# Reordering of the start phase (modulation matmuls, first norm, first projections), a later start for the ridden modulation weights, and a longer pause in the dt stage

A Trainium2 kernel in Tile, reviewed for correctness before it was run.

## The reference

~~~python
import jax
import jax.numpy as jnp
from jax import lax
import numpy as np
D_MODEL = 2048
BATCH = 1
SEQ = 256
DEPTH = 1
GRID_W = 64
CTX_LEN = 256
EPS = 1e-6
N_MOD = 6
GLA_HEADS = 4
GLA_DK = D_MODEL // 2
GLA_DV = D_MODEL
GLA_HK = GLA_DK // GLA_HEADS
GLA_HV = GLA_DV // GLA_HEADS
GLA_RANK = 16
GLA_NORMALIZER = 16.0
GLA_CHUNK = 64
SSD_DI = 2 * D_MODEL
SSD_HEADDIM = 64
SSD_HEADS = SSD_DI // SSD_HEADDIM
SSD_GROUPS = 8
SSD_HPG = SSD_HEADS // SSD_GROUPS
SSD_STATE = 128
SSD_CONV = 3
SSD_CHUNK = 128
SSD_CONV_CH = SSD_DI + 2 * SSD_GROUPS * SSD_STATE
PEER_HEADS = 8
PEER_NKEYS = 128
PEER_EXPERTS = PEER_NKEYS * PEER_NKEYS
PEER_DKEY = 256
PEER_TOPK = 16
PEER_BLOCK = 128
IN_SIZES = (GLA_DK, GLA_DK, GLA_DV, GLA_DV, GLA_RANK, GLA_RANK,
            SSD_DI, SSD_CONV_CH, SSD_HEADS, SSD_HEADS, 2 * D_MODEL)
IN_COLS = sum(IN_SIZES)
IN_SPLITS = [int(s) for s in np.cumsum(IN_SIZES)[:-1]]
kernel_name = 'hybrid_gla_ssd_peer_prefix_block'
def rmsnorm(x, w):
    xf = x.astype(jnp.float32)
    y = xf * lax.rsqrt(jnp.mean(xf * xf, axis=-1, keepdims=True) + EPS)
    return (y * w.astype(jnp.float32)).astype(x.dtype)
def modulate(h, shift, scale):
    return h * (1.0 + scale) + shift
def _chunks(t, size):
    b, l = t.shape[:2]
    return jnp.moveaxis(t.reshape(b, l // size, size, *t.shape[2:]), 1, 0)
def _unchunk(t):
    t = jnp.moveaxis(t, 0, 1)
    return t.reshape(t.shape[0], t.shape[1] * t.shape[2], *t.shape[3:])
def _flip(t):
    return jnp.flip(t, axis=1)
def gla_scan(q, k, v, g, s0):
    mask = jnp.tril(jnp.ones((GLA_CHUNK, GLA_CHUNK), dtype=bool))
    def step(s, inp):
        qc, kc, vc, gc = inp
        b = jnp.cumsum(gc, axis=1)
        b_last = b[:, -1]
        qd = qc * jnp.exp(b)
        kd = kc * jnp.exp(-b)
        a = jnp.where(mask, jnp.einsum('bihk,bjhk->bhij', qd, kd), 0.0)
        o = jnp.einsum('bhij,bjhv->bihv', a, vc) + jnp.einsum('bihk,bhkv->bihv', qd, s)
        kt = kc * jnp.exp(b_last[:, None] - b)
        s = s * jnp.exp(b_last)[..., None] + jnp.einsum('bjhk,bjhv->bhkv', kt, vc)
        return s, o
    s, o = lax.scan(step, s0, (_chunks(q, GLA_CHUNK), _chunks(k, GLA_CHUNK),
                               _chunks(v, GLA_CHUNK), _chunks(g, GLA_CHUNK)))
    return _unchunk(o), s
def ssd_scan(xs, dt, a, bm, cm, s0):
    mask = jnp.tril(jnp.ones((SSD_CHUNK, SSD_CHUNK), dtype=bool))
    def step(s, inp):
        xc, dtc, bc, cc = inp
        cum = jnp.cumsum(dtc * a, axis=1)
        cum_t = jnp.moveaxis(cum, 1, -1)
        seg = cum_t[..., :, None] - cum_t[..., None, :]
        decay = jnp.exp(jnp.where(mask, seg, -jnp.inf))
        cb = jnp.einsum('bign,bjgn->bgij', cc, bc)
        xdt = xc * dtc[..., None]
        y = jnp.einsum('bghij,bjghp->bighp', cb[:, :, None] * decay, xdt)
        y = y + jnp.einsum('bign,bghnp->bighp', cc, s) * jnp.exp(cum)[..., None]
        c_last = cum[:, -1]
        w = jnp.exp(c_last[:, None] - cum)[..., None] * xdt
        s = s * jnp.exp(c_last)[..., None, None] + jnp.einsum('bjgn,bjghp->bghnp', bc, w)
        return s, y
    s, y = lax.scan(step, s0, (_chunks(xs, SSD_CHUNK), _chunks(dt, SSD_CHUNK),
                               _chunks(bm, SSD_CHUNK), _chunks(cm, SSD_CHUNK)))
    return _unchunk(y), s
def dwconv2d(t, rows, w, b):
    bn, l, ch = t.shape
    img = t.reshape(bn, rows, l // rows, ch)
    y = lax.conv_general_dilated(
        img, w.reshape(SSD_CONV, SSD_CONV, 1, ch).astype(t.dtype), (1, 1), 'SAME',
        dimension_numbers=('NHWC', 'HWIO', 'NHWC'), feature_group_count=ch)
    return y.reshape(bn, l, ch) + b
def branch_core(h, rows, p, init):
    bn, l, _ = h.shape
    f32 = jnp.float32
    (q, k, v, r, lr_f, lr_b, z, xbc, dt_f, dt_b, gl) = jnp.split(h @ p['w_in'], IN_SPLITS, axis=-1)
    qh = q.reshape(bn, l, GLA_HEADS, GLA_HK).astype(f32) * GLA_HK ** -0.5
    kh = k.reshape(bn, l, GLA_HEADS, GLA_HK).astype(f32)
    vh = v.reshape(bn, l, GLA_HEADS, GLA_HV).astype(f32)
    def log_decay(lr, w2, b2):
        logit = (lr @ w2 + b2).astype(f32)
        return (jax.nn.log_sigmoid(logit) / GLA_NORMALIZER).reshape(bn, l, GLA_HEADS, GLA_HK)
    g_f = log_decay(lr_f, p['w_lr2_f'], p['b_lr_f'])
    g_b = log_decay(lr_b, p['w_lr2_b'], p['b_lr_b'])
    xbc = jax.nn.silu(dwconv2d(xbc, rows, p['conv_w'], p['conv_b']))
    xs, bm, cm = jnp.split(xbc, [SSD_DI, SSD_DI + SSD_GROUPS * SSD_STATE], axis=-1)
    xs = xs.reshape(bn, l, SSD_GROUPS, SSD_HPG, SSD_HEADDIM).astype(f32)
    bm = bm.reshape(bn, l, SSD_GROUPS, SSD_STATE).astype(f32)
    cm = cm.reshape(bn, l, SSD_GROUPS, SSD_STATE).astype(f32)
    def dt_act(dt, bias):
        return jax.nn.softplus((dt + bias).astype(f32)).reshape(bn, l, SSD_GROUPS, SSD_HPG)
    dtf = dt_act(dt_f, p['dt_bias_f'])
    dtb = dt_act(dt_b, p['dt_bias_b'])
    a_f = -jnp.exp(p['a_log_f'].astype(f32)).reshape(SSD_GROUPS, SSD_HPG)
    a_b = -jnp.exp(p['a_log_b'].astype(f32)).reshape(SSD_GROUPS, SSD_HPG)
    if init is None:
        zg = jnp.zeros((bn, GLA_HEADS, GLA_HK, GLA_HV), f32)
        zs = jnp.zeros((bn, SSD_GROUPS, SSD_HPG, SSD_STATE, SSD_HEADDIM), f32)
        init = (zg, zg, zs, zs)
    s_gf, s_gb, s_sf, s_sb = init
    o_f, s_gf = gla_scan(qh, kh, vh, g_f, s_gf)
    o_b, s_gb = gla_scan(_flip(qh), _flip(kh), _flip(vh), _flip(g_b), s_gb)
    o_gla = o_f + _flip(o_b)
    y_f, s_sf = ssd_scan(xs, dtf, a_f, bm, cm, s_sf)
    y_b, s_sb = ssd_scan(_flip(xs), _flip(dtb), a_b, _flip(bm), _flip(cm), s_sb)
    d = p['d_skip'].astype(f32).reshape(SSD_GROUPS, SSD_HPG)[..., None]
    y_ssd = y_f + _flip(y_b) + d * xs
    return (o_gla, r, y_ssd, z, gl), (s_gf, s_gb, s_sf, s_sb)
def branch_out(pieces, p):
    o_gla, r, y_ssd, z, gl = pieces
    bn, l = r.shape[:2]
    dtype = r.dtype
    f32 = jnp.float32
    o = o_gla * lax.rsqrt(jnp.mean(o_gla * o_gla, axis=-1, keepdims=True) + EPS)
    o = (o * p['gla_norm_w'].astype(f32)).reshape(bn, l, GLA_DV) * jax.nn.silu(r.astype(f32))
    y_a = o.astype(dtype) @ p['w_gla_out']
    y = y_ssd.reshape(bn, l, SSD_DI) * jax.nn.silu(z.astype(f32))
    y = y.reshape(bn, l, SSD_GROUPS, SSD_DI // SSD_GROUPS)
    y = y * lax.rsqrt(jnp.mean(y * y, axis=-1, keepdims=True) + EPS)
    y = y.reshape(bn, l, SSD_DI) * p['ssd_norm_w'].astype(f32)
    y_b = y.astype(dtype) @ p['w_ssd_out']
    ga, gb = jnp.split(jax.nn.sigmoid(gl + p['b_gate']), 2, axis=-1)
    return (ga * y_a + gb * y_b) @ p['w_o']
def peer(h, w_q, sub_keys, u, v):
    bn, l, d = h.shape
    t = h.reshape(-1, d)
    n_tok = t.shape[0]
    q = (t @ w_q).astype(jnp.float32).reshape(n_tok, PEER_HEADS, 2, PEER_DKEY // 2)
    s = jnp.einsum('thpd,hpkd->thpk', q, sub_keys.astype(jnp.float32))
    sv, si = lax.top_k(s, PEER_TOPK)
    cand = sv[:, :, 0, :, None] + sv[:, :, 1, None, :]
    cv, ci = lax.top_k(cand.reshape(n_tok, PEER_HEADS, PEER_TOPK * PEER_TOPK), PEER_TOPK)
    i1 = jnp.take_along_axis(si[:, :, 0], ci // PEER_TOPK, axis=-1)
    i2 = jnp.take_along_axis(si[:, :, 1], ci % PEER_TOPK, axis=-1)
    idx = i1 * PEER_NKEYS + i2
    gate = jax.nn.softmax(cv, axis=-1)
    nb = n_tok // PEER_BLOCK
    def block(args):
        tb, ib, gb = args
        ue = jnp.take(u, ib, axis=0)
        act = jax.nn.gelu(jnp.einsum('td,thkd->thk', tb, ue).astype(jnp.float32), approximate=False)
        ve = jnp.take(v, ib, axis=0)
        return jnp.einsum('thk,thkd->td', (act * gb).astype(tb.dtype), ve)
    y = lax.map(block, (t.reshape(nb, PEER_BLOCK, d),
                        idx.reshape(nb, PEER_BLOCK, PEER_HEADS, PEER_TOPK),
                        gate.reshape(nb, PEER_BLOCK, PEER_HEADS, PEER_TOPK)))
    return y.reshape(bn, l, d)
def setup_inputs(seed: int = 0) -> dict:
    key = jax.random.key(seed)
    ks = iter(jax.random.split(key, 40))
    f32 = jnp.float32
    def nrm(shape, scale):
        return jax.random.normal(next(ks), shape, f32) * scale
    def dt_bias(shape):
        dt = jnp.exp(jax.random.uniform(next(ks), shape, f32, float(np.log(1e-3)), float(np.log(1e-1))))
        return dt + jnp.log(-jnp.expm1(-dt))
    def a_log(shape):
        return jnp.log(jax.random.uniform(next(ks), shape, f32, 1.0, 16.0))
    D = D_MODEL
    return {
        'x': nrm((BATCH, SEQ, D), 1.0),
        'c': nrm((BATCH, D), 1.0),
        'ctx': nrm((BATCH, CTX_LEN, D), 1.0),
        'c_ctx': nrm((D,), 1.0),
        'w_ada': nrm((DEPTH, D, N_MOD * D), 0.5 * D ** -0.5),
        'b_ada': nrm((DEPTH, N_MOD * D), 0.01),
        'norm1_w': 1.0 + nrm((DEPTH, D), 0.01),
        'w_in': nrm((DEPTH, D, IN_COLS), D ** -0.5),
        'b_gate': nrm((DEPTH, 2 * D), 0.01),
        'w_lr2_f': nrm((DEPTH, GLA_RANK, GLA_DK), GLA_RANK ** -0.5),
        'b_lr_f': nrm((DEPTH, GLA_DK), 0.01),
        'w_lr2_b': nrm((DEPTH, GLA_RANK, GLA_DK), GLA_RANK ** -0.5),
        'b_lr_b': nrm((DEPTH, GLA_DK), 0.01),
        'gla_norm_w': 1.0 + nrm((DEPTH, GLA_HV), 0.01),
        'w_gla_out': nrm((DEPTH, GLA_DV, D), GLA_DV ** -0.5),
        'conv_w': nrm((DEPTH, SSD_CONV, SSD_CONV, SSD_CONV_CH), 1.0 / SSD_CONV),
        'conv_b': nrm((DEPTH, SSD_CONV_CH), 0.01),
        'a_log_f': a_log((DEPTH, SSD_HEADS)),
        'a_log_b': a_log((DEPTH, SSD_HEADS)),
        'dt_bias_f': dt_bias((DEPTH, SSD_HEADS)),
        'dt_bias_b': dt_bias((DEPTH, SSD_HEADS)),
        'd_skip': 1.0 + nrm((DEPTH, SSD_HEADS), 0.01),
        'ssd_norm_w': 1.0 + nrm((DEPTH, SSD_DI), 0.01),
        'w_ssd_out': nrm((DEPTH, SSD_DI, D), SSD_DI ** -0.5),
        'w_o': nrm((DEPTH, D, D), D ** -0.5),
        'norm2_w': 1.0 + nrm((DEPTH, D), 0.01),
        'peer_wq': nrm((DEPTH, D, PEER_HEADS * PEER_DKEY), D ** -0.5),
        'peer_keys': nrm((DEPTH, PEER_HEADS, 2, PEER_NKEYS, PEER_DKEY // 2), (PEER_DKEY // 2) ** -0.5),
        'peer_u': nrm((DEPTH, PEER_EXPERTS, D), D ** -0.5),
        'peer_v': nrm((DEPTH, PEER_EXPERTS, D), PEER_HEADS ** -0.5),
        'final_norm_w': 1.0 + nrm((D,), 0.01),
    }
def reference(x, c, ctx, c_ctx, w_ada, b_ada, norm1_w, w_in, b_gate, w_lr2_f, b_lr_f,
              w_lr2_b, b_lr_b, gla_norm_w, w_gla_out, conv_w, conv_b, a_log_f, a_log_b,
              dt_bias_f, dt_bias_b, d_skip, ssd_norm_w, w_ssd_out, w_o, norm2_w,
              peer_wq, peer_keys, peer_u, peer_v, final_norm_w):
    rows = x.shape[1] // GRID_W
    for layer in range(DEPTH):
        p = {
            'w_in': w_in[layer], 'b_gate': b_gate[layer],
            'w_lr2_f': w_lr2_f[layer], 'b_lr_f': b_lr_f[layer],
            'w_lr2_b': w_lr2_b[layer], 'b_lr_b': b_lr_b[layer],
            'gla_norm_w': gla_norm_w[layer], 'w_gla_out': w_gla_out[layer],
            'conv_w': conv_w[layer], 'conv_b': conv_b[layer],
            'a_log_f': a_log_f[layer], 'a_log_b': a_log_b[layer],
            'dt_bias_f': dt_bias_f[layer], 'dt_bias_b': dt_bias_b[layer],
            'd_skip': d_skip[layer], 'ssd_norm_w': ssd_norm_w[layer],
            'w_ssd_out': w_ssd_out[layer], 'w_o': w_o[layer],
        }
        mod_x = jnp.split((jax.nn.silu(c) @ w_ada[layer] + b_ada[layer])[:, None, :], N_MOD, axis=-1)
        mod_c = jnp.split((jax.nn.silu(c_ctx) @ w_ada[layer] + b_ada[layer])[None, None, :], N_MOD, axis=-1)
        hc = modulate(rmsnorm(ctx, norm1_w[layer]), mod_c[0], mod_c[1])
        hx = modulate(rmsnorm(x, norm1_w[layer]), mod_x[0], mod_x[1])
        core_c, ctx_states = branch_core(hc, 1, p, None)
        core_x, _ = branch_core(hx, rows, p, ctx_states)
        x = x + mod_x[2] * branch_out(core_x, p)
        hx2 = modulate(rmsnorm(x, norm2_w[layer]), mod_x[3], mod_x[4])
        x = x + mod_x[5] * peer(hx2, peer_wq[layer], peer_keys[layer], peer_u[layer], peer_v[layer])
        if layer < DEPTH - 1:
            ctx = ctx + mod_c[2] * branch_out(core_c, p)
            hc2 = modulate(rmsnorm(ctx, norm2_w[layer]), mod_c[3], mod_c[4])
            ctx = ctx + mod_c[5] * peer(hc2, peer_wq[layer], peer_keys[layer], peer_u[layer], peer_v[layer])
    return rmsnorm(x, final_norm_w)
_first_inputs = setup_inputs
def setup_inputs(seed=0):
    import zlib
    import numpy as np
    out = dict(_first_inputs(seed))
    spreads = {}
    factors = {}
    for name, (base, spread) in spreads.items():
        noise = np.random.default_rng([zlib.crc32(name.encode()), seed]).standard_normal(out[name].shape)
        drawn = base * np.exp(spread * noise) if base else spread * noise
        out[name] = jnp.asarray(drawn.astype(out[name].dtype))
    for name, factor in factors.items():
        out[name] = (out[name] * factor).astype(out[name].dtype)
    return out
_narrow_inputs = setup_inputs
def setup_inputs(seed=0):
    out = dict(_narrow_inputs(seed))
    wider = {'ctx': 3.24,
     'c_ctx': 4.79,
     'b_ada': 5.64,
     'norm1_w': 12.0,
     'b_gate': 12.0,
     'w_lr2_f': 4.46,
     'b_lr_f': 12.0,
     'w_lr2_b': 4.87,
     'b_lr_b': 12.0,
     'gla_norm_w': 12.0,
     'conv_b': 12.0,
     'd_skip': 12.0,
     'ssd_norm_w': 12.0,
     'norm2_w': 10.76,
     'final_norm_w': 6.22}
    for name, times in wider.items():
        mean = out[name].mean()
        out[name] = (mean + times * (out[name] - mean)).astype(out[name].dtype)
    return out
_drawn_inputs = setup_inputs
def setup_inputs(seed=0):
    import zlib
    import numpy as np
    out = dict(_drawn_inputs(seed))
    spreads = {}
    factors = {'b_gate': 5.229,
     'b_lr_f': 8.0,
     'b_lr_b': 8.0,
     'gla_norm_w': 3.7,
     'd_skip': 28.107,
     'a_log_f': 16.197,
     'a_log_b': 27.52,
     'dt_bias_f': 17.469,
     'dt_bias_b': 27.624,
     'ssd_norm_w': 2.772,
     'norm2_w': 2.858}
    for name, (base, spread) in spreads.items():
        noise = np.random.default_rng([zlib.crc32(name.encode()), seed]).standard_normal(out[name].shape)
        drawn = base * np.exp(spread * noise) if base else spread * noise
        out[name] = jnp.asarray(drawn.astype(out[name].dtype))
    for name, factor in factors.items():
        out[name] = (out[name] * factor).astype(out[name].dtype)
    return out
~~~

## The kernel before

This version passed the check below.

Parts that the change does not touch are left out, as marked.

~~~python
from collections import deque
from contextlib import ExitStack
import numpy as np
import concourse.bass as bass
import concourse.tile as tile
from concourse import mybir
from concourse._compat import with_exitstack
F32 = mybir.dt.float32
F32R = mybir.dt.float32r
U32 = mybir.dt.uint32
AF = mybir.ActivationFunctionType
OP = mybir.AluOpType
AX = mybir.AxisListType
PSUM = bass.MemoryType.PSUM
DRAM = bass.MemoryType.DRAM
P = 128
D = 2048
T = 256
KT = D // P
EPS = 1e-6
NLE = "natural_log_exp_and_others"
BACK = 14
class Stream:
    def __init__(self, nc, pool, loads, splits):
        self.nc, self.pool, self.loads, self.splits = nc, pool, loads, splits
        self.plan, self.raw, self.done = [], {}, {}
        self.cur = self.nd = self.ns = 0
        self.limit = self.side = None
        self.rides, self.aboard, self.nr = [], deque(), 0
    def _load(self, i):
        t = self.pool.tile([P, 1024], F32, name="raw", tag="raw", bufs=self.loads - self.splits)
        self.nc.sync.dma_start(t, self.plan[i])
        self.raw[i] = t
    def _split(self, i):
        t = self.raw.pop(i)
        hi = self.pool.tile([P, 1024], F32R, name="hi", tag="hi", bufs=self.splits + 1)
        lo = self.pool.tile([P, 1024], F32R, name="lo", tag="lo", bufs=self.splits + 1)
# ... lines 38 to 40 left out
    def board(self):
        n = 2 if self.side else 1
        while self.nr < len(self.rides) and len(self.aboard) + n <= (7 if self.side else 3):
            for _ in range(n):
                if not self.side:
                    t = self.pool.tile([P, 512], F32, name="ride", tag="ride", bufs=4)
                elif self.nr % 7 > 1:
                    t = self.side[0].tile([P, 1024], F32, name="raw0", tag="raw0", bufs=5)
                else:
                    t = self.side[1].tile([P, 1024], F32, name="s4", tag="s4", bufs=5)
                self.nc.sync.dma_start(t, self.rides[self.nr])
                self.aboard.append(t)
                self.nr += 1
    def alight(self):
        return [self.aboard.popleft() for _ in range(2)]
    def ahead(self):
        n = len(self.plan) if self.limit is None else self.limit
        while self.nd < min(n, self.cur + self.loads):
            self._load(self.nd)
            self.nd += 1
        while self.ns < min(n, self.cur + self.splits):
            self._split(self.ns)
            self.ns += 1
    def get(self):
        self.cur += 1
        self.ahead()
        return self.done.pop(self.cur - 1)
class Pairs(list):
    def __getitem__(self, at):
        p, k, tok = at
        return list.__getitem__(self, k // 2)[p, k % 2, tok]
@with_exitstack
def hybrid_block_kernel(ctx, tc, A, out):
# ... lines 74 to 76 left out
    consts = ctx.enter_context(tc.tile_pool(name="consts", bufs=1))
    streams = ctx.enter_context(tc.tile_pool(name="streams", bufs=1))
    dram = ctx.enter_context(tc.tile_pool(name="dram", bufs=1, space=DRAM))
    psum = ctx.enter_context(tc.tile_pool(name="psum", bufs=1, space=PSUM))
    st = Stream(nc, streams, 6, 3)
    def mmbank(shape=(P, 512)):
        return psum.tile(list(shape), F32, name="mm", tag="mm", bufs=4)
    def scbank(shape=(P, 512)):
        return psum.tile(list(shape), F32, name="sc", tag="sc", bufs=3)
    def cload(name, shape):
        t = consts.tile(list(shape), F32, name=name)
# ... lines 88 to 91 left out
    W = A["w_f"]
    Q0, K0, R0, Z0, X0, B0, C0, G0 = 0, 8, 16, 32, 64, 96, 104, 112
    FILL = 4
# ... lines 95 to 105 left out
    def unit_chunks(u):
        k, a, b = u
        first, n = {"k": (K0 + 2 * a + b, 1), "q": (Q0 + 2 * a, 2), "r": (R0 + 4 * a, 4), "xs": (X0 + 4 * a + b, 1),
                    "B": (B0 + a, 1), "C": (C0 + a, 1), "z": (Z0 + 4 * a + 2 * b, 2), "gl": (G0 + 2 * a, 2),
                    "v": (0, 0)}[k]
        if k == "v":
            return sum((v_chunks(a, q) for q in range(4)), [])
        if k == "k" and a < 2:
            return [W[first, 1]]
        return sum((f_chunks(W, first + i) for i in range(n)), [])
    START = []
    for c in range(10):
        todo = [("v", c - 2, 0), ("ld", c - 2, 0), ("v", c - 2, 1), ("ld", c - 2, 1)] if c > 1 else []
        if 4 < c < 9:
            todo.append(("k", c - 5, 0))
        for i in range(8):
            if c < 8 and i % 2:
                START.append(("ada", c, i // 2))
            if i == 3 and 0 < c < 9:
                START.append(("h", c - 1, 0))
            if todo:
                START.append(todo.pop(0))
    plan = []
    for k, a, b in START:
        if k == "ada":
            st.rides += [A["w_ada0"][a, 2 * b + i] for i in range(2)]
        elif k == "v" and b == 0:
            plan.append(A["w_v"][0, a])
        elif k == "ld" and b == 0 and a % 2 == 0:
            plan.append(A["w_ld"][a // 2])
        elif k == "k":
            plan.append(W[K0 + a, 0])
    st.limit = len(plan)
    ride = [A["w_ada1"][b, i] for b in range(15) for i in range(16)]
    start_rides = len(st.rides)
    st.rides += ride
    for u in units:
        plan += unit_chunks(u)
    assert len(plan) - st.limit >= len(ride)
    for f in range(16):
        plan += f_chunks(A["w_ga"], f)
# ... lines 147 to 151 left out
    QORD = [(j, e, h) for h in range(2) for j in range(2) for e in range(2)]
    QORD += [(j, e, h) for j in range(2, 8) for e in range(2) for h in range(2)]
    plan += [A["w_q"][2 * j + e, h] for j, e, h in QORD]
    NB = 32
    for b in range(NB + BACK):
        for i in range(4):
            if b < NB:
                plan += f_chunks(A["u"], 4 * b + i)
            if b >= BACK:
                plan += [A["v"][b - BACK, 2 * i + j] for j in range(2)]
    st.plan = plan
    es_h = ExitStack()
    hpool = es_h.enter_context(tc.tile_pool(name="hh", bufs=1))
    Hhi = hpool.tile([P, KT, 512], F32R, name="Hhi")
    Hlo = hpool.tile([P, KT, 512], F32R, name="Hlo")
    es_w = ExitStack()
    w4 = es_w.enter_context(tc.tile_pool(name="w4", bufs=1, reuse_waits="tile"))
    es_x = ExitStack()
    xp = es_x.enter_context(tc.tile_pool(name="xp", bufs=1))
    xc = xp.tile([P, KT, 512], F32, name="xc")
    cc = cload("cc", [P, KT, 2])
    for i in range(4):
        nc.sync.dma_start(xc[:, 4 * i:4 * i + 4], A["xc"][:, 4 * i:4 * i + 4])
    st.side = (xp, w4)
    st.board()
    st.ahead()
    jp = xp.tile([P, P], F32, name="jp")
    nc.gpsimd.iota(jp, pattern=[[1, P]], base=0, channel_multiplier=-1, allow_small_or_imprecise_dtypes=True)
    ident = consts.tile([P, P], F32, name="ident")
    nc.vector.tensor_scalar(ident, jp, 0.0, None, op0=OP.is_equal)
    sel2 = consts.tile([P, 2], F32, name="sel2")
    nc.vector.tensor_reduce(sel2, ident.rearrange("p (j m) -> p m j", m=32)[:, 0:2, :], axis=AX.X, op=OP.add)
    ones = consts.tile([P, P], F32, name="ones")
    nc.vector.memset(ones, 1.0)
    eps = consts.tile([P, 1], F32, name="eps")
    nc.vector.memset(eps, EPS)
    maskF = consts.tile([P, P], F32, name="maskF")
    nc.vector.tensor_scalar(maskF, jp, 0.0, None, op0=OP.is_ge)
    maskB = consts.tile([P, P], F32, name="maskB")
    nc.vector.tensor_scalar(maskB, jp, 0.0, None, op0=OP.is_le)
    selF, selB = (m.bitcast(U32)[:, None, :].to_broadcast([P, 2, P]) for m in (maskF, maskB))
    b_ada = cload("b_ada", [P, 96])
    nw1 = cload("nw1", [P, KT])
# ... lines 195 to 204 left out
    mods = consts.tile([P, 2, 96], F32, name="mods")
    cS = consts.tile([P, KT, 32], F32, name="cS")
# ... lines 207 to 209 left out
    adb = psum.tile([P, 512], F32, name="ad")
    def ada_piece(i, raws=None):
        raws = [r.rearrange("p (k n) -> p k n", k=2) for r in (raws or st.alight())]
        for g in range(4):
            mm_(adb[32 * g:32 * g + 32, :], cS[:, 4 * i + g, :], raws[g // 2][:, g % 2, :], start=i == 0, stop=i == 3,
                tile_position=(0, 32 * g), skip_group_check=True)
    def ada_out(b):
        sb = ada_sb()
# ... lines 218 to 221 left out
        for t in range(4):
            mm_(p2[:, t], sb[:, t * P:(t + 1) * P], sel2, start=True, stop=True)
        yield
        if b < 8:
            dst, bias = (v.rearrange("p m (s n) -> p s m n", s=2)[:, :, :, 2 * b:2 * b + 2]
                         for v in (mods[:, :, 0:32], b_ada[:, None, 0:32].to_broadcast([P, 2, 32])))
            nc.vector.tensor_add(dst, p2.rearrange("p (s n) m -> p s m n", s=2), bias)
        else:
            n = 4 * b
            nc.vector.tensor_add(mods[:, :, n:n + 4], p2.rearrange("p t m -> p m t"),
                                 b_ada[:, None, n:n + 4].to_broadcast([P, 2, 4]))
        ended.add(("ada", b))
        yield
    s1 = xp.tile([P, 2, KT], F32, name="s1")
    rs1 = xp.tile([P, 512], F32, name="rs1")
    def norm1():
        pst = scbank()
        for i in range(4):
            sq = [xp.tile([P, 512], F32, name="sq1", tag="sq1", bufs=3) for _ in range(2)]
            for j in range(4):
                nc.scalar.activation(sq[min(j, 1)], xc[:, 4 * i + j], AF.Square)
                if j:
                    nc.vector.tensor_add(sq[0], sq[0], sq[1])
            mm_(pst, ones, sq[0], start=i == 0, stop=i == 3)
            yield
        nc.scalar.activation(rs1, pst, AF.Ln, bias=eps, scale=1.0 / D)
        nc.scalar.activation(rs1, rs1, AF.Exp, scale=-0.5)
        for c in range(8):
            q = slice(2 * c, 2 * c + 2)
            nc.vector.tensor_mul(xc[:, q], xc[:, q], rs1[:, None, :].to_broadcast([P, 2, 512]))
            yield
    def h_pair(c):
        q = slice(2 * c, 2 * c + 2)
        nc.vector.scalar_tensor_tensor(s1[:, :, q], mods[:, :, 16 + 2 * c:18 + 2 * c], 1.0,
                                       nw1[:, None, q].to_broadcast([P, 2, 2]), op0=OP.add, op1=OP.mult)
        for k in (2 * c, 2 * c + 1):
            for m in range(2):
                s = slice(256 * m, 256 * m + 256)
                nc.vector.tensor_scalar(xc[:, k, s], xc[:, k, s], s1[:, m, k:k + 1], mods[:, m, k:k + 1],
                                        op0=OP.mult, op1=OP.add)
            nc.scalar.activation(Hhi[:, k], xc[:, k], AF.Copy)
        for k in (2 * c, 2 * c + 1):
            nc.vector.tensor_sub(Hlo[:, k], xc[:, k], Hhi[:, k].bitcast(F32))
    def mm3(ps, W2, h0, n, hi, lo, tok, start, stop):
        Whi, Wlo = (w.rearrange("p (k f) -> p k f", f=P) for w in W2)
        for j in range(n):
            k = h0 + j
            mm_(ps, Whi[:, j, :], hi[:, k, tok], start=start and j == 0, stop=False)
            mm_(ps, Whi[:, j, :], lo[:, k, tok], start=False, stop=False)
            mm_(ps, Wlo[:, j, :], hi[:, k, tok], start=False, stop=stop and j == n - 1)
    def v_part(pv, W2, k, j):
        Whi, Wlo = W2
        for tb in range(4):
            tok = slice(P * tb, P * tb + P)
            mm_(pv[tb], Hhi[:, k, tok], Whi[:, j, :], start=k == 0, stop=False)
            mm_(pv[tb], Hhi[:, k, tok], Wlo[:, j, :], start=False, stop=False)
            mm_(pv[tb], Hlo[:, k, tok], Whi[:, j, :], start=False, stop=k == KT - 1)
    def v_weights():
        return [w.rearrange("p (k f) -> p k f", k=2) for w in st.get()]
    bg, later, ended = [], [], set()
    ticks = 0
    ride_n, ride_sum = 0, None
    def step():
        todo = later[:]
        later.clear()
        for g in list(bg):
            if next(g, "end") == "end":
                bg.remove(g)
        for f in todo:
            f()
    def tick(riding=True):
        nonlocal ticks
        step()
        ticks += 1
        st.board()
        if riding and st.aboard and ride_n < 240:
            ride_piece()
    def ride_piece():
        nonlocal ride_n, ride_sum
        b, k = divmod(ride_n, KT)
        t = st.aboard.popleft()
        if k == 0:
            nc.vector.tensor_scalar(t, t, cS[:, k, 0:1], None, op0=OP.mult)
        else:
            nc.vector.scalar_tensor_tensor(t, t, cS[:, k, 0:1], ride_sum, op0=OP.mult, op1=OP.add)
        ride_sum = t
        ride_n += 1
        if k == KT - 1:
            bg.insert(0, ride_out(b, t))
    def ride_out(b, sums):
# ... lines 312 to 314 left out
        for j in range(t):
            mm_(p2[:, j:j + 1], sums[:, j * P:(j + 1) * P], ones[:, 0:1], start=True, stop=True)
        yield
        nc.vector.tensor_add(mods[:, 0, n:n + t], p2, b_ada[:, n:n + t])
        yield
    def drain():
        while bg or later:
            step()
    XT, CT = slice(0, 256), slice(0, 512)
    pv0 = [mmbank() for _ in range(4)]
    n1 = norm1()
    ada_sb = lambda: w4.tile([P, 512], F32, name="s4", tag="s4", bufs=5)
    plr = pdt = None
    Kt = {a: w4.tile([P, 2, 512], F32, name="s4", tag="s4", bufs=5) for a in range(2)}
    for k, a, b in START:
        if k == "ada":
            ada_piece(b)
            if st.nr < start_rides:
                st.board()
            if b == 3:
                bg.append(ada_out(a))
            next(n1, None)
            next(n1, None)
        elif k == "h":
            while ("ada", a) not in ended:
                step()
            h_pair(a)
        elif k == "v":
            if b == 0:
                wv = v_weights()
            v_part(pv0, wv, 2 * a + b, b)
        elif k == "ld":
            kt = 2 * a + b
            if kt == 0:
                plr, pdt = scbank(), scbank()
            if kt % 4 == 0:
                ld = [w.rearrange("p (w k f) -> p w k f", w=2, f=P) for w in st.get()]
            for w, pp in enumerate((plr, pdt)):
                Whi, Wlo = (t[:, w, kt % 4] for t in ld)
                mm_(pp, Whi, Hhi[:, kt, CT], start=kt == 0, stop=False)
                mm_(pp, Whi, Hlo[:, kt, CT], start=False, stop=False)
                mm_(pp, Wlo, Hhi[:, kt, CT], start=False, stop=kt == KT - 1)
        else:
            pk = scbank()
            mm3(pk, st.get(), 0, 8, Hhi, Hlo, CT, True, True)
            later.append(lambda a=a, pk=pk: nc.scalar.activation(Kt[a // 2][:, a % 2], pk, AF.Copy))
        step()
    es_x.close()
    wk = es_w.enter_context(tc.tile_pool(name="wk", bufs=1, reuse_waits="tile"))
    st.limit = st.side = None
    st.ahead()
    st.board()
    SZ = {"s1": 256, "s2": 512, "s4": 1024}
    NBUF = {"s1": 10, "s2": 22, "s4": 5}
    def wt(tag, shape, dtype=F32):
        assert int(np.prod(shape[1:])) <= SZ[tag]
        return (w4 if tag == "s4" else wk).tile(list(shape), dtype, name=tag, tag=tag, bufs=NBUF[tag])
    lrS = wk.tile([P, 512], F32R, name="lrS")
    nc.scalar.activation(lrS, plr, AF.Copy)
    nc.vector.tensor_sub(lrS[64:96], plr[64:96], lrS[64:96].bitcast(F32))
    o_d = dram.tile([P, KT, T], F32, name="o_d")
    y_d = dram.tile([P, 32, T], F32, name="y_d")
    g_d = dram.tile([P, 32, T], F32, name="g_d")
    cum_d = dram.tile([P, T], F32, name="cum_d")
    dec_d = dram.tile([P, 1], F32, name="dec_d")
    x1_d = dram.tile([P, KT, T], F32, name="x1_d")
    S = 1.0 / 16.0
    Df = wk.tile([P, 2, P], F32, name="Df")
    Db = wk.tile([P, 2, P], F32, name="Db")
# ... lines 384 to 395 left out
    def decay(hd):
# ... lines 397 to 404 left out
        def one(d, k):
            pl = scbank()
            mm_(pl, w2[:, d, k * P:(k + 1) * P], lrS, start=True, stop=True)
            bias = b_lr[:, d, 2 * hd + k:2 * hd + k + 1]
            B = Bt[hd][d]
            yield
            ab, mn = wt("s2", [P, 512]), wt("s2", [P, 512])
            nc.scalar.activation(ab, pl, AF.Abs, bias=bias)
            nc.vector.tensor_scalar(mn, pl, bias, 0.0, op0=OP.add, op1=OP.min)
            nc.scalar.activation(ab, ab, AF.Exp, scale=-1.0)
            nc.scalar.activation(ab, ab, AF.Ln, bias=1.0)
# ... lines 416 to 422 left out
            else:
                o, s, z = slice(257, 512), slice(256, 511), 256
            nc.vector.tensor_tensor_scan(B[:, k, o], ones[:, 0:1].to_broadcast([P, 255]), mn[:, s], 0.0, op0=OP.mult, op1=OP.add)
            nc.vector.memset(B[:, k, z:z + 1], 0.0)
            yield
        jobs = [one(d, k) for d in range(2) for k in range(2)]
        live = []
        while jobs or live:
            if jobs:
                live.append(jobs.pop(0))
            live = [j for j in live if next(j, "end") != "end"]
            yield
    def gla(hd):
        K, Q, V = Kt[hd], Qt[hd], Vt[hd]
        P1 = scbank((P, 4, P))
        E = []
        def exps(d):
            B = Bt[hd][d]
# ... lines 441 to 515 left out
        O = [wt("s2", [P, 2, 256]) for _ in range(2)]
# ... lines 517 to 533 left out
        for e in range(4):
            mm_(pm, ones, q2[e // 2][:, e % 2], start=e == 0, stop=e == 3)
        while hd not in Rt:
            yield
        yield
# ... lines 539 to 549 left out
    def gla_all():
        nxt = decay(0)
        for hd in range(4):
            yield from nxt
            while hd not in Vt or hd not in Qt:
                yield
            nxt = decay(hd + 1) if hd < 3 else iter(())
            for n, _ in enumerate(gla(hd)):
                if n >= 9:
                    next(nxt, None)
                yield
            ended.add(("gla", hd))
    tm = wk.tile([P, 8, P], F32, name="tm")
    decB = wk.tile([P, P], F32, name="decB")
    rows = (slice(0, 64), slice(64, 128))
    def dt_stage(pd):
        na = consts.tile([P, 1], F32, name="na")
# ... lines 567 to 604 left out
        s = slice(2 * P, 3 * P)
        nc.vector.tensor_scalar(w[rows[0], s], w[rows[0], s], cl[rows[0], 7:8], None, op0=OP.mult)
        s = slice(3 * P, 4 * P)
        nc.vector.tensor_scalar(w[rows[1], s], w[rows[1], s], cl[rows[1], 6:7], None, op0=OP.mult)
        nc.vector.tensor_mul(w, w, dt)
        nc.vector.tensor_copy(cl[rows[0], 8:9], cl[rows[0], 4:5])
        nc.vector.tensor_copy(cl[rows[1], 8:9], cl[rows[1], 5:6])
        nc.gpsimd.dma_start(dec_d, cl[:, 8:9])
        nc.gpsimd.dma_start(decB, dec_d.rearrange("r o -> o r").to_broadcast([P, P]))
        yield
        for half in range(2):
            pt = scbank((P, 4, P))
            for i in range(4):
                m = 4 * half + i
                src = dt[:, m * P:m * P + P] if m < 2 else w[:, (m - 2) * P:(m - 1) * P] if m < 6 else cum[:, (m - 6) * P:(m - 5) * P]
                nc.tensor.transpose(pt[:, i], src, ident)
            nc.scalar.activation(tm[:, 4 * half:4 * half + 4], pt, AF.Copy)
        yield
    def conv(ps, f, nx, o):
# ... lines 624 to 628 left out
        for t in (1, 3, 5, 7, 0, 2, 6, 8):
# ... lines 630 to 632 left out
            nc.vector.scalar_tensor_tensor(dst, xi[:, r0 + dr:r1 + dr, c0 + dc:c1 + dc], w[:, t:t + 1], dst,
                                           op0=OP.mult, op1=OP.add)
            if ctx_taps and t in (1, 5):
                u, d, r = ctx_taps.pop()
                nc.vector.scalar_tensor_tensor(o[:, d], ps[:, r], w[:, u:u + 1], o[:, d], op0=OP.mult, op1=OP.add)
            if t in (3, 7, 2):
                yield
    def hb(row):
        return row[:, :, None].to_broadcast([P, 8, 64])
    def ssd(g):
        X, Bf, C, Z = Xt[g], Bm[g], Ct[g], Zt[g]
        hs = [slice(64 * d + 8 * g, 64 * d + 8 * g + 8) for d in range(2)]
        v8 = lambda t: t.rearrange("p (h q) -> p h q", q=64)
        def load_cum(i):
# ... lines 647 to 649 left out
            for d in range(2):
                nc.gpsimd.dma_start(t[:, d], src[None, d].to_broadcast([P, 2, 256]))
            return t
        def turn(tb):
# ... lines 654 to 668 left out
        for n in range(2):
            s = slice(n * P, n * P + P)
            mm_(pC[:, n], Bf[:, s], C[:, s], start=True, stop=True)
        yield
        yield
# ... lines 674 to 676 left out
        for m in (maskF, maskB):
            t = wt("s1", [P, 2, P])
            nc.vector.tensor_mul(t, pC, m[:, None, :].to_broadcast([P, 2, P]))
            cbm.append(t)
        px = turn(2)
# ... lines 682 to 700 left out
        def seg(i):
            cu = cus[i]
            E = wt("s4", [P, 2, 2, 256])
# ... lines 704 to 729 left out
        for n in range(2):
            p = scbank()
            mm_(p, Bk[:, 2 + n], wx[n], start=True, stop=True)
            p1.append(p)
            S1[n] = wt("s2", [P, 512])
            nc.vector.tensor_mul(v8(S1[n]), v8(S0[n]), hb(decB[:, hs[n]]))
        yield
        Y = wt("s4", [P, 4, 256])
        def weigh_(i):
            cu, E = cus[i], Es[i]
            c4 = cu.rearrange("p d h t -> p (d h) t")
            nc.vector.tensor_mul(c4, c4, C[:, None, :].to_broadcast([P, 4, 256]))
            for d in range(2):
                nc.vector.tensor_mul(E[:, d], E[:, d],
                                     cbm[d].rearrange("p n i -> p (n i)")[:, None, :].to_broadcast([P, 2, 256]))
        def outs(i):
            cu, E = cus[i], Es[i]
            py = scbank((P, 256))
            for n in range(2):
                s = slice(n * P, n * P + P)
                for m in (2, 3, 0, 1):
                    for h in range(2):
# ... lines 752 to 757 left out
                        mm_(py[64 * h:64 * h + 64, s], lhsT, rhs, start=m == 2, stop=m == 1,
                            tile_position=(0, 64 * h), skip_group_check=True)
            ys.append(py)
        def evac(i):
# ... lines 762 to 770 left out
        for i in range(5):
# ... lines 772 to 781 left out
            if i < 4:
                yield
                if i < 3 or g < 7:
                    yield
        ended.add(("ssd", g))
# ... lines 787 to 794 left out
        pm = scbank((P, 256))
        mm_(pm, ones, q2[:, 0], start=True, stop=True)
        yield
        rs = wt("s1", [P, 256])
# ... lines 799 to 809 left out
    def ftile(ps, tok, first=0):
        for h in range(first, 2):
            mm3(ps, st.get(), 8 * h, 8, Hhi, Hlo, tok, h == first, h == 1)
            tick()
    def pair():
# ... lines 815 to 818 left out
    def wait(what):
        while what not in ended:
            step()
    def silu_group(g):
# ... lines 823 to 845 left out
    def gl_out(a, ps):
        t = op.tile([P, 2, 256], F32, name="mt", tag="mt", bufs=2) if op else wt("s2", [P, 2, 256])
# ... lines 848 to 853 left out
    def split_in(pool, src, n, hi, lo):
        for i in range(n // 4):
            t = op.tile([P, 4, T], F32, name="yr", tag="yr", bufs=2)
            nc.gpsimd.dma_start(t, src[:, 4 * i:4 * i + 4])
            if i % 2 == 0:
                hi.append(pool.tile([P, 8, T], F32R, name="yh", tag="yh", bufs=n // 8))
                lo.append(pool.tile([P, 8, T], F32R, name="yl", tag="yl", bufs=n // 8))
# ... lines 861 to 864 left out
    def open_out():
        nonlocal op
        es_w.close()
        op = es_o.enter_context(tc.tile_pool(name="op", bufs=1, side="right", reuse_waits="tile"))
        gate_load(0)
        gate_load(1)
    def gate_load(i):
        if i < 16:
            G.append(op.tile([P, 2, 256], F32, name="gt", tag="gt", bufs=3))
            nc.gpsimd.dma_start(G[-1], g_d[:, 2 * i:2 * i + 2])
    def to_out():
        while ("y", 7) not in ended:
            yield
        open_out()
        yield from split_in(op, o_d, 16, ohi, olo)
    for u in units:
        kind, a, b = u
        if kind == "k":
            if b == 0 and a > 1:
                Kt[a] = wt("s4", [P, 2, 512])
            ps = mmbank()
            ftile(ps, CT, int(a < 2))
            later.append(lambda a=a, b=b, ps=ps: k_out(a, b, ps))
        elif kind == "q":
            ps = pair()
            later.append(lambda a=a, ps=ps: q_out(a, ps))
        elif kind == "v":
            pv = [mmbank() for _ in range(4)]
            for i in range(8):
# ... lines 894 to 898 left out
            v_evac(a, pv)
        elif kind == "r":
            pr = [pair(), pair()]
            later.append(lambda a=a, pr=pr: r_out(a, pr))
        elif kind in ("xs", "B", "C"):
            nx = 1 if kind == "C" else 2
            ps = mmbank()
# ... lines 906 to 909 left out
            if kind == "xs":
                Xt.setdefault(a, []).append(o)
            elif kind == "B":
                Bm[a] = o
            else:
                Ct[a] = o
        elif kind == "z":
            Zt.setdefault(a, []).append(pair())
            if b == 1:
# ... lines 919 to 921 left out
                if a == 7:
                    bg.append(to_out())
        elif kind == "gl":
            ps = pair()
            later.append(lambda a=a, ps=ps: gl_out(a, ps))
# ... lines 927 to 929 left out
    mp = es_m.enter_context(tc.tile_pool(name="mp", bufs=1, reuse_waits="tile"))
    Ma, Mhi = [], Pairs()
    Mlo = mp.tile([P, KT, T], F32R, name="Mlo")
    es_y = ExitStack()
    yp = es_y.enter_context(tc.tile_pool(name="yp", bufs=1, reuse_waits="tile"))
    def gated(n, t, ps):
        gate_load(n + 2)
        if n < 15:
            nc.scalar.activation(G[1], G[1], AF.Sigmoid)
        nc.vector.tensor_mul(t, ps, G.pop(0))
    def oproj(ps, hi, lo):
        n = len(hi)
        for h in range(n):
            mm3(ps, st.get(), 0, 8, hi[h], lo[h], slice(0, 256), h == 0, h == n - 1)
    ysplit = split_in(yp, y_d, 32, yhi, ylo)
    nc.scalar.activation(G[0], G[0], AF.Sigmoid)
    for i in range(8):
        ps = mmbank((P, 2, 256))
        for e in range(2):
            oproj(ps[:, e], ohi, olo)
            next(ysplit, None)
        t = mp.tile([P, 2, T], F32, name="ma", tag="mx", bufs=8)
        gated(i, t, ps)
        Ma.append(t)
        step()
    for i in range(8):
# ... lines 956 to 958 left out
        t = op.tile([P, 2, 256], F32, name="mt", tag="mt", bufs=2)
        s = slice(2 * i, 2 * i + 2)
        gated(8 + i, t, ps)
        nc.vector.tensor_add(t, t, Ma.pop(0))
        h = mp.tile([P, 2, T], F32R, name="Mhi", tag="mx", bufs=8)
        nc.scalar.activation(h, t, AF.Copy)
# ... lines 965 to 968 left out
    x1p = es_o2.enter_context(tc.tile_pool(name="x1p", bufs=1, side="right", reuse_waits="tile"))
    x1 = x1p.tile([P, KT, T], F32, name="x1")
    fill = []
    def wo_load(i):
        if i < 8:
            nc.gpsimd.dma_start(x1[:, 2 * i:2 * i + 2], A["xc"][:, 2 * i:2 * i + 2, 0:256])
            if i < 2 * FILL:
                fill.append(x1p.tile([P, 1024], F32, name="fill", tag="fill", bufs=2 * FILL))
# ... lines 977 to 981 left out
    sc2 = x1p.tile([P, KT], F32, name="sc2")
    nc.vector.scalar_tensor_tensor(sc2, mods[:, 0, 64:80], 1.0, nw2, op0=OP.add, op1=OP.mult)
    def stats(s2, i):
        if i and i < 7:
            nc.gpsimd.tensor_tensor(acc, acc, s2, op=OP.add)
        if i >= 6:
            for e in range(2):
                mm_(pst, ones, (acc if i == 6 else s2)[:, e], start=i == 6 and e == 0, stop=i == 7 and e == 1)
    for i in range(8):
        ps = mmbank((P, 2, 256))
        for e in range(2):
            for h in range(2):
                mm3(ps[:, e], st.get(), 8 * h, 8, Mhi, Mlo, slice(0, 256), h == 0, h == 1)
        wo_load(i + 2)
        if prev:
# ... lines 997 to 1002 left out
        s2 = x1p.tile([P, 2, 256], F32, name="x1q", tag="x1q", bufs=3)
# ... lines 1004 to 1013 left out
    rs2 = x1p.tile([P, 256], F32, name="rs2")
# ... lines 1015 to 1017 left out
    h2p = ctx.enter_context(tc.tile_pool(name="h2p", bufs=1, side="left", reuse_waits="tile"))
    h2hi = h2p.tile([P, KT, T], F32R, name="h2hi")
    h2lo = h2p.tile([P, KT, T], F32R, name="h2lo")
# ... lines 1021 to 1031 left out
    r_d = dram.tile([KT, P], F32, name="r_d")
    def mod5_row():
        pr = scbank((KT, P))
        nc.tensor.transpose(pr, mods[:, 0, 80:96], ident)
        t = kp.tile([KT, P], F32, name="m5", tag="m5", bufs=1)
        nc.scalar.activation(t, pr, AF.Copy)
        nc.gpsimd.dma_start(r_d, t)
    ACT_ = {}
    ap_ = ctx.enter_context(tc.tile_pool(name="acts", bufs=1, reuse_waits="tile"))
    es_k = ExitStack()
    kp = es_k.enter_context(tc.tile_pool(name="kp", bufs=1, reuse_waits="tile"))
    keys = [kp.tile([P, 8, P], F32, name="keys", tag="cand", bufs=2) for _ in range(2)]
    for i in range(2):
        nc.gpsimd.dma_start(keys[i], A["keys"][:, 8 * i:8 * i + 8])
    iota = kp.tile([P, P], F32, name="iota")
    nc.gpsimd.iota(iota, pattern=[[1, P]], base=0, channel_multiplier=0, allow_small_or_imprecise_dtypes=True)
    sv = [kp.tile([P, 16, 16], F32, name=f"sv{t}") for t in range(2)]
    si = [kp.tile([P, 16, 16], F32, name=f"si{t}") for t in range(2)]
    pT = kp.tile([P, 3, 256], F32, name="pT")
    G_d = dram.tile([NB, P, 16, 4, 16], F32, name="G_d")
    TOP = bass.MemoryType
    def top16(rows):
        n = rows[0][2].shape[-1]
        s2 = [kp.tile([P, 256], F32, name="s2", tag="s2", bufs=2) for _ in rows]
# ... lines 1056 to 1065 left out
    def scores(i, ps):
        q = kp.tile([P, 2, 256], F32, name="qs", tag="o1", bufs=3)
# ... lines 1068 to 1071 left out
        for t in range(2):
            for e in range(2):
                mm_(pc[:, t, e], q[:, e, t * P:t * P + P], keys[i // 4][:, 2 * i % 8 + e], start=True, stop=True)
        sS = kp.tile([P, 2, 2, P], F32, name="sS", tag="o2", bufs=3)
        nc.scalar.activation(sS, pc, AF.Copy)
        yield
        for t in range(2):
            ix = kp.tile([P, 2, 16], U32, name="ix", tag="ix", bufs=2)
# ... lines 1080 to 1082 left out
    def pairs(t):
        v4 = sv[t].rearrange("p (h two) k -> p h two k", two=2)
        i4 = si[t].rearrange("p (h two) k -> p h two k", two=2)
        cv = kp.tile([P, 8, 16], F32, name="cv", tag="cv", bufs=1)
        ci = kp.tile([P, 8, 16], U32, name="ci", tag="ci", bufs=1)
        cands = []
        for h in range(0, 8, 4):
            cand = kp.tile([P, 4, 16, 16], F32, name="cand", tag="cand", bufs=2)
            nc.gpsimd.tensor_tensor(cand, v4[:, h:h + 4, 0, :, None].to_broadcast([P, 4, 16, 16]),
                                    v4[:, h:h + 4, 1, None, :].to_broadcast([P, 4, 16, 16]), op=OP.add)
            cands.append(cand)
        for _ in range(2):
# ... lines 1095 to 1099 left out
        tok = kp.tile([P, 3, 8, 16], F32, name="tok", tag="tok", bufs=1)
        eqs = []
        def total():
            eq, w, h = eqs.pop(0)
            nc.vector.tensor_reduce(tok[:, w, h:h + 4], eq, axis=AX.X, op=OP.add)
        for w in range(2):
            cu = kp.tile([P, 8, 16], U32, name="cu", tag="cu", bufs=2)
            cf = kp.tile([P, 8, 16], F32, name="cf", tag="cf", bufs=2)
# ... lines 1108 to 1112 left out
            for h in range(0, 8, 4):
                eq = kp.tile([P, 4, 16, 16], F32, name="eq", tag="cand", bufs=2)
                nc.vector.tensor_tensor(eq, cf[:, h:h + 4, :, None].to_broadcast([P, 4, 16, 16]),
                                        iota[:, None, None, 0:16].to_broadcast([P, 4, 16, 16]), op=OP.is_equal)
                nc.gpsimd.tensor_tensor(eq, eq, i4[:, h:h + 4, w, None, :].to_broadcast([P, 4, 16, 16]), op=OP.mult)
                yield
                if eqs:
# ... lines 1120 to 1123 left out
        gt = tok[:, 2]
        nc.vector.tensor_sub(gt, cv, cv[:, :, 0:1].to_broadcast([P, 8, 16]))
        nc.scalar.activation(gt, gt, AF.Exp)
        sm = kp.tile([P, 8], F32, name="sm", tag="sm", bufs=2)
        nc.vector.tensor_reduce(sm, gt, axis=AX.X, op=OP.add)
        nc.vector.reciprocal(sm, sm)
        nc.vector.tensor_mul(gt, gt, sm[:, :, None].to_broadcast([P, 8, 16]))
        yield
        pp = scbank((P, 3, P))
# ... lines 1133 to 1136 left out
    def gates(t):
        built, done = [], []
        def mul(q, o1, o2, Gs, c):
            pg = scbank((P, 4, P))
            for j in range(4):
                mm_(pg[:, j], o1[:, j], o2[:, j], start=True, stop=True)
            done.append((pg, q, Gs, c))
        def ev(pg, q, Gs, c):
# ... lines 1145 to 1148 left out
        for c in range(8 * t, 8 * t + 8):
            Gs = kp.tile([P, P, 16], F32, name="Gs", tag="Gs", bufs=2)
            for q in range(4):
                if (4 * c + q) % 4 != 3:
                    yield
                    while done:
                        ev(*done.pop(0))
                    while built:
                        mul(*built.pop(0))
                o1 = kp.tile([P, 4, P], F32, name="o1", tag="o1", bufs=3)
                o2 = kp.tile([P, 4, P], F32, name="o2", tag="o2", bufs=3)
# ... lines 1160 to 1164 left out
                n = 16 * c + 4 * q + 2
                nc.vector.tensor_tensor(o2[:, 2:4], iota[:, None, :].to_broadcast([P, 2, P]),
                                        pT[:, 1, n:n + 2, None].to_broadcast([P, 2, P]), op=OP.is_equal)
                built.append((q, o1, o2, Gs, c))
        while built or done:
            yield
            while done:
                ev(*done.pop(0))
            while built:
                mul(*built.pop(0))
# ... lines 1175 to 1178 left out
    ada_sb = lambda: kp.tile([P, 512], F32, name="o2", tag="o2", bufs=3)
# ... lines 1180 to 1192 left out
    def u_tile(b, i):
# ... lines 1194 to 1203 left out
        if i == 0:
            ACT_[b] = ap_.tile([P, 4, 256], F32, name="act", tag="act", bufs=BACK + 2)
# ... lines 1206 to 1213 left out
    vp = ctx.enter_context(tc.tile_pool(name="vp", bufs=1, reuse_waits="tile"))
    yacc = vp.tile([P, 2, D], F32, name="yacc")
    def gload(b):
        t = vp.tile([P, 16, 4, 16], F32, name="Gb", tag="Gb", bufs=2)
        nc.gpsimd.dma_start(t, G_d[b])
        return t
    def weigh(b, gb):
        a = ACT_.pop(b)
        hi = vp.tile([P, 4, 256], F32R, name="ph", tag="ph", bufs=2)
        lo = vp.tile([P, 4, 256], F32R, name="pl", tag="pl", bufs=2)
# ... lines 1224 to 1229 left out
    ssq = vp.tile([P, 2, 4], F32, name="ssq")
    def act_tile(shape):
        return ap_.tile(list(shape), F32, name="late", tag="act", bufs=BACK + 2)
# ... lines 1233 to 1255 left out
    def fin(t, i, y, ps):
        q = vp.tile([P, 512], F32, name="q3", tag="q3", bufs=3)
# ... lines 1258 to 1260 left out
    def square():
        for t, i, y in squares:
            q = vp.tile([P, 512], F32, name="q4", tag="q4", bufs=2)
# ... lines 1264 to 1267 left out
    def end(t):
        rs = vp.tile([P, 1], F32, name=f"rs{t}")
# ... lines 1270 to 1331 left out
def _layouts(I):
    f = lambda a: np.ascontiguousarray(a)
    L = {}
# ... lines 1335 to 1373 left out
def kernel(**inputs):
# ... lines 1375 to 1379 left out
    for k, a in lay.items():
        arrays[f"in_{k}_dram"] = a
        aps[k] = nc.dram_tensor(f"in_{k}_dram", a.shape, mybir.dt.from_np(a.dtype), kind="ExternalInput").ap()
    out = nc.dram_tensor("out_0_dram", (P, 2, D), F32, kind="ExternalOutput").ap()
# ... lines 1384 to 1389 left out
~~~

## The change

The change tightens the start of the kernel. The four steps of the first norm become their own entries in the start schedule. Each pair of normalised columns is scaled just before it is needed, and the v and decay-rate projections follow one column pair behind the modulation blocks instead of two. Weight splitting waits until the norm has been issued, the remaining modulation weights are consumed only after 16 ticks, and the dt stage pauses four steps before its transposes, so that early engine time goes to the critical path.

~~~diff
--- before.py
+++ after.py
@@ -52,14 +52,14 @@
                 self.aboard.append(t)
                 self.nr += 1
     def alight(self):
         return [self.aboard.popleft() for _ in range(2)]
-    def ahead(self):
+    def ahead(self, splits=True):
         n = len(self.plan) if self.limit is None else self.limit
-        while self.nd < min(n, self.cur + self.loads):
+        while self.nd < min(n, self.cur + self.loads if splits else self.loads - self.splits):
             self._load(self.nd)
             self.nd += 1
-        while self.ns < min(n, self.cur + self.splits):
+        while splits and self.ns < min(n, self.cur + self.splits):
             self._split(self.ns)
             self.ns += 1
     def get(self):
         self.cur += 1
@@ -113,19 +113,23 @@
         if k == "k" and a < 2:
             return [W[first, 1]]
         return sum((f_chunks(W, first + i) for i in range(n)), [])
     START = []
-    for c in range(10):
-        todo = [("v", c - 2, 0), ("ld", c - 2, 0), ("v", c - 2, 1), ("ld", c - 2, 1)] if c > 1 else []
-        if 4 < c < 9:
+    for c in range(9):
+        todo = [("v", c - 1, 0), ("ld", c - 1, 0), ("v", c - 1, 1), ("ld", c - 1, 1)] if c else []
+        if c > 4:
             todo.append(("k", c - 5, 0))
-        for i in range(8):
-            if c < 8 and i % 2:
-                START.append(("ada", c, i // 2))
-            if i == 3 and 0 < c < 9:
+        for i in range(4):
+            if c < 8:
+                START.append(("ada", c, i))
+            if c and i == 0:
                 START.append(("h", c - 1, 0))
-            if todo:
-                START.append(todo.pop(0))
+            if not c:
+                START.append(("norm", i, 0))
+            if c == 8 or i:
+                START += todo[:2 - (i > 1)]
+                del todo[:2 - (i > 1)]
+        START += todo
     plan = []
     for k, a, b in START:
         if k == "ada":
             st.rides += [A["w_ada0"][a, 2 * b + i] for i in range(2)]
@@ -173,9 +177,9 @@
     for i in range(4):
         nc.sync.dma_start(xc[:, 4 * i:4 * i + 4], A["xc"][:, 4 * i:4 * i + 4])
     st.side = (xp, w4)
     st.board()
-    st.ahead()
+    st.ahead(False)
     jp = xp.tile([P, P], F32, name="jp")
     nc.gpsimd.iota(jp, pattern=[[1, P]], base=0, channel_multiplier=-1, allow_small_or_imprecise_dtypes=True)
     ident = consts.tile([P, P], F32, name="ident")
     nc.vector.tensor_scalar(ident, jp, 0.0, None, op0=OP.is_equal)
@@ -242,15 +246,14 @@
                 nc.scalar.activation(sq[min(j, 1)], xc[:, 4 * i + j], AF.Square)
                 if j:
                     nc.vector.tensor_add(sq[0], sq[0], sq[1])
             mm_(pst, ones, sq[0], start=i == 0, stop=i == 3)
-            yield
+            if i != 1:
+                yield
         nc.scalar.activation(rs1, pst, AF.Ln, bias=eps, scale=1.0 / D)
         nc.scalar.activation(rs1, rs1, AF.Exp, scale=-0.5)
-        for c in range(8):
-            q = slice(2 * c, 2 * c + 2)
-            nc.vector.tensor_mul(xc[:, q], xc[:, q], rs1[:, None, :].to_broadcast([P, 2, 512]))
-            yield
+        nc.vector.tensor_mul(xc[:, 0:2], xc[:, 0:2], rs1[:, None, :].to_broadcast([P, 2, 512]))
+        yield
     def h_pair(c):
         q = slice(2 * c, 2 * c + 2)
         nc.vector.scalar_tensor_tensor(s1[:, :, q], mods[:, :, 16 + 2 * c:18 + 2 * c], 1.0,
                                        nw1[:, None, q].to_broadcast([P, 2, 2]), op0=OP.add, op1=OP.mult)
@@ -261,8 +264,11 @@
                                         op0=OP.mult, op1=OP.add)
             nc.scalar.activation(Hhi[:, k], xc[:, k], AF.Copy)
         for k in (2 * c, 2 * c + 1):
             nc.vector.tensor_sub(Hlo[:, k], xc[:, k], Hhi[:, k].bitcast(F32))
+        if c < 7:
+            q = slice(2 * c + 2, 2 * c + 4)
+            nc.vector.tensor_mul(xc[:, q], xc[:, q], rs1[:, None, :].to_broadcast([P, 2, 512]))
     def mm3(ps, W2, h0, n, hi, lo, tok, start, stop):
         Whi, Wlo = (w.rearrange("p (k f) -> p k f", f=P) for w in W2)
         for j in range(n):
             k = h0 + j
@@ -293,9 +299,9 @@
         nonlocal ticks
         step()
         ticks += 1
         st.board()
-        if riding and st.aboard and ride_n < 240:
+        if riding and st.aboard and ride_n < 240 and ticks > 16:
             ride_piece()
     def ride_piece():
         nonlocal ride_n, ride_sum
         b, k = divmod(ride_n, KT)
@@ -332,10 +338,12 @@
             if st.nr < start_rides:
                 st.board()
             if b == 3:
                 bg.append(ada_out(a))
-            next(n1, None)
-            next(n1, None)
+        elif k == "norm":
+            next(n1)
+            if a == 3:
+                st.ahead()
         elif k == "h":
             while ("ada", a) not in ended:
                 step()
             h_pair(a)
@@ -610,9 +618,10 @@
         nc.vector.tensor_copy(cl[rows[0], 8:9], cl[rows[0], 4:5])
         nc.vector.tensor_copy(cl[rows[1], 8:9], cl[rows[1], 5:6])
         nc.gpsimd.dma_start(dec_d, cl[:, 8:9])
         nc.gpsimd.dma_start(decB, dec_d.rearrange("r o -> o r").to_broadcast([P, P]))
-        yield
+        for _ in range(4):
+            yield
         for half in range(2):
             pt = scbank((P, 4, P))
             for i in range(4):
                 m = 4 * half + i
~~~

## The check

The check is the build for the chip, then a run in the instruction-level simulator with its race detector on. The run must end, and the outputs must be finite and agree with the reference within bounds. The ways it can end:

A. it passes
B. a data race: two accesses to the same memory (SBUF, PSUM or DRAM) that nothing orders, a PSUM bank conflict among them
C. a semaphore race: a wait that different increments can meet, or an increment or clear that is not ordered with a wait and can change what the wait sees
D. deadlock or hang: instructions wait on each other for ever, whether the build finds the cycle, the simulator stops, or the run times out
E. NaN or inf turns up in an output or on the way
F. wrong values: finite, but they differ from the reference by more than the check allows
G. a read of memory that was never written or still holds another tile's data, or an access out of bounds
H. the build refuses the kernel: no space, an operand or instruction that the hardware rules do not allow, or a check of the builder such as low-precision accumulation
I. the chip stops the program with an error

## The review, before the run

**Schedule coverage.** For c = 0 the list is ada, norm four times over.
- For c = 1..7, i = 0 gives `ada(c,0)` and `h(c-1)`. i = 1 takes two of `todo`, i = 2 and i = 3 take one each, and `START += todo` appends k for c = 5..7.
- c = 8 has no ada. It gives h(7), then 2 + 2 + 1 entries of `todo`.
- All 32 ada, 8 h, 16 v, 16 ld and 4 k entries appear once. v and ld of pair c-1 follow h(c-1).
- k(c-5) reads column tiles 0..7 and first runs after h(4). Safe.

**Norm generator.** `if i != 1: yield` gives yields after i = 0, 2 and 3, plus the final one. That is four, matching four bare `next(n1)` calls, so there is no StopIteration. All squares of `xc` are emitted before the first in-place multiply. Pair 0 is scaled at norm 3, and `h_pair(c)` scales pair c+1 for c < 7, so every pair is scaled once before its use.

**Stream counts.** `ahead(False)` parses as `min(n, 3)`: three loads into three `raw` slots.
- The full `ahead()` runs at norm 3, before the first `get()` at v(0,0). `done.pop(0)` therefore finds item 0.
- The plan is built from the same START list: 8 + 4 + 4 = 16 items, and 16 gets before `limit` is lifted.
- Loads 3..5 precede splits 0..2 in the code, as before.

**hi/lo ring, four slots.** The order is now v4=6, ld4=7, k0=8, v5=9, k1=10.
- At v5's get, split 12 must wait because 7, 9, 10 and 11 fill the ring. Nothing before ld(5,1) or v(5,1) needs 12, so the ring drains.
- The old order had the same v, ld, k, v run.

**`adb`.** `ada_out(c)` is advanced in the step right after `ada(c,3)`. At least one more START entry separates it from `ada(c+1,0)`. The old list allowed only one step at c = 0 to 1 and passed, so the copy is emitted before the overwrite. The PSUM page's rule that a starting matmul clears bits per bank and quadrant is met as before: each group of 32 partitions starts only at piece 0.

**`sc` banks (3).** `pst` is finished after the Ln. Then `plr` and `pdt` hold two, and `p2` and `pk` share the third.
- k now sits close to `ada_out`, so `pk` may wait for `p2`, or the reverse.
- The release of `p2` is one DVE add. The release of `pk` is one ScalarE copy into `Kt`. Neither depends on the other tile, so there is no cycle.

**`s4` slots (5).** Around k0 the holders are rides 49 and 50, one `ada_sb` and Kt[0]. After 56 and 57 board, 49 is gone: five at most. Kt[1] is first written at k2, after all 32 ada pieces, so pressure is lower than before.

**Rides.** Units supply 144 f-tiles × 2 − 4 + 24 = 308 chunks, about one tick each. Losing 16 leaves 292 for 240 pieces. Even if the 24 v chunks do not ride, 268 remain. While idle, three tiles stay aboard in four `ride` slots. Had this fallen far enough short, `mods` columns would be read unwritten.

**dt stage.** This deserves the least trust, because its caller is not shown. Three extra steps delay the write of `tm`, and `ssd(0)` must not be emitted before it.
- `ssd(0)` needs four xs, B, C and both z units. That is at least 20 ticks, plus convs, after `pdt` is ready. A few extra steps fit.
- `pt` is written and evacuated without a yield between, so it holds no bank across steps.
- The `w`, `dt` and `cum` tiles live three steps longer, at a time when the work tags are lightly used.

**Numerics.** Same operations and operands, with the same accumulation order inside each sum.

Chances: A 87, B 1, C 0.5, D 3, E 0.5, F 2, G 3.5, H 2, I 0.5.

Forecast: A

## The result

The version passed the check. It also gave the right result on a Trainium2 chip.

## An earlier try

An earlier version of this change deadlocked:

~~~text
DeadlockException: Deadlock detected!
Tile raw_104 (needed by I-105, InstDMACopy from kernel.py::32) is waiting for a slot of tag 'raw' (without tag= or offset=, a tile's tag is its name) of pool 'streams' (bufs=3); all of that tag's slots are held by raw_100, raw_102, raw_98.
If the tiles on a line above must be live at the same time, raise bufs= for their tag or give some of them another tag.
  line 1393, in kernel: with tile.TileContext(nc) as tc:
~~~

From that version to this one:

~~~diff
--- before.py
+++ after.py
@@ -49,19 +49,19 @@
                 else:
                     t = self.side[1].tile([P, 1024], F32, name="s4", tag="s4", bufs=5)
                 self.nc.sync.dma_start(t, self.rides[self.nr])
                 self.aboard.append(t)
                 self.nr += 1
     def alight(self):
         return [self.aboard.popleft() for _ in range(2)]
     def ahead(self, splits=True):
         n = len(self.plan) if self.limit is None else self.limit
-        while self.nd < min(n, self.cur + self.loads):
+        while self.nd < min(n, self.cur + self.loads if splits else self.loads - self.splits):
             self._load(self.nd)
             self.nd += 1
         while splits and self.ns < min(n, self.cur + self.splits):
             self._split(self.ns)
             self.ns += 1
     def get(self):
         self.cur += 1
         self.ahead()
         return self.done.pop(self.cur - 1)
~~~

## Which parts matter

Each of these was run through the same check:

- the change without its part at lines 117 to 127 (from `for c in range(10):`) of the kernel before: was refused by the build ("  line 1389, in kernel: with tile.TileContext(nc) as tc:")
- the change without its part at lines 177 to 252 (from `st.ahead()`) of the kernel before: was refused by the build ("  line 1394, in kernel: with tile.TileContext(nc) as tc:")

## Why

**Raw slots in the start phase.** Tag `raw` has `bufs=self.loads - self.splits`, that is 6 - 3 = 3 slots. In this version the early `st.ahead(False)` stops at `self.loads - self.splits` = 3 loads, so every emitted load has a slot. Nothing needs a fourth until `st.ahead()` at norm 3, where loads 3..5 are followed directly by splits 0..2, in the same call.

The earlier try decides this place. It differed only in that loop's bound and asked for `self.cur + self.loads` = 6 loads with splitting off. In code order, loads 0..2 come first and take the three slots. The fourth load comes next in the same loop. The splits that would read and release those tiles come much later, at norm 3.

The message says the same: `raw_104` waits, and `raw_100`, `raw_102`, `raw_98` hold all slots. The tile numbers step by two, which fits four consecutive `_load` calls.

The kernel before also emitted six loads, but its splits followed at once. The message does not print the link that closes the cycle. A possible one is that rides boarded between the two calls, through the same `nc.sync`, come after the waiting load. `ada_piece` needs them, and its evacuation is emitted before the splits.

**Norm generator against its callers.** `if i != 1: yield` leaves three yields in the loop and one after the multiply. The START list holds four `("norm", i, 0)` entries, so the fourth `next(n1)` emits Ln, Exp and the scaling of pair 0.

Both runs with a part left out break this count:
- Without the START part there are no norm entries, so the generator never moves.
- Without the part from line 177 to 252, which also holds the early `st.ahead(False)`, the old generator yields after each of its four sums. Four calls stop before `rs1` is written.

In both, `h_pair` still reads `rs1[:, None, :]` with no writer emitted. Both were refused at build. The printed text names only the `with tile.TileContext(nc) as tc:` line, so it does not show which check objected. A fifth norm entry would raise StopIteration at `next(n1)` (not run).

**Scaling of `xc`.** Pair 0 is scaled at norm 3. `h_pair(c)` scales pair c+1 while `c < 7`, and START calls the pairs in order. Each pair is scaled once, before its modulation. Dropping the guard would index past column 15 (not run).

**`adb`.** `bg.append(ada_out(a))` is followed by `step()` in the same trip, and a further START entry lies before the next `start=i == 0`. The old list had only one step between blocks 0 and 1. The lines that hold the copy are left out above. The Trainium skill's PSUM page says a starting matmul clears written-bits per bank and 32-partition quadrant. Each group starts only at piece 0, so no group's partial sum is lost.

**Rides.** The delay `ticks > 16` costs up to 16 pieces. By the review's count the units supply 308 chunks for 240 pieces. The kernel's own assert compares chunk count with ride count and does not include the delay, so the margin has to cover it.

**Not settled.** No run isolates the ride delay or the four yields in `dt_stage`. The pass shows that they do not break the result. Neither a need for them nor a gain in time is shown.

## On a chip

This version also gave the right result on a Trainium2 chip, so for correctness the chip run agrees with the simulator. Nothing shown gives a time for either version, so whether the start phase became shorter stays open.

## The review in hindsight

The forecast was right. The deciding step was in the stream counts: "`ahead(False)` parses as `min(n, 3)`: three loads into three `raw` slots." The earlier try had six there and deadlocked, so this reading of the conditional's precedence, set against `bufs`, was the one that mattered most. The count of four yields against four `next(n1)` calls was the second. Both runs with a part left out unbalance that pair and were refused.

The review wrote of the dt stage "This deserves the least trust", because its caller is not shown. That caution was fair, and no run isolates that stage. The failures that the runs show lie in the start phase: the load bound and the changed schedule and norm. The stream paragraph closed its suspicion with the right number but did not say what a larger bound would do with the splits moved to norm 3. A reader could take the bound for a detail rather than a condition that the build depends on.

The `sc` bank and `s4` slot counts were worked out with numbers, and the pass agrees with them.

## What to carry to other kernels

When a change separates the loads of a ring from the work that frees them, count the loads emitted before the first release against `bufs`. A look-ahead that was safe with the release directly behind it can deadlock once the release moves later. When a generator is advanced by entries of a schedule, count its yields against those entries, and check which statements lie after the last yield that is reached. Change both sides together: here either one without the other was refused at build.
